# A change to a kernel

A Trainium2 kernel in raw Bass. Each change is traced through the code before it is run; then its result is given, and at the end why.

## The inputs

From the reference program:

~~~python
D_MODEL = 1024
BATCH = 1
SEQ = 256
DEPTH = 2
BLOCK_Q = 128
EPS = 1e-6
MLA_HEADS = 6
MLA_Q_LORA = 384
MLA_KV_LORA = 256
MLA_NOPE = 64
MLA_ROPE = 32
MLA_V = 64
ROPE_THETA = 10000.0
DSA_HEADS = 5
DSA_DIM = 64
IDX_HEADS = 8
IDX_DIM = 64
DSA_TOPK = 256
SB_HEADS = 5
SB_DIM = 64
REL_BUCKETS = 32
REL_MAX_DIST = 128
D_FF = -(-8 * D_MODEL // (3 * 256)) * 256
PLE_DIM = 256
MIX_WIDTH = MLA_HEADS * MLA_V + DSA_HEADS * DSA_DIM + SB_HEADS * SB_DIM
IN_SPLITS = (MLA_Q_LORA, MLA_KV_LORA, MLA_ROPE,
             DSA_HEADS * DSA_DIM, DSA_DIM, DSA_DIM,
             IDX_HEADS * IDX_DIM, IDX_DIM, IDX_HEADS,
             SB_HEADS * SB_DIM, SB_HEADS * SB_DIM, SB_HEADS * SB_DIM)
D_IN = sum(IN_SPLITS)
N_A = DEPTH // 2
N_B = DEPTH - N_A
HEAD_DIM = 64
MIX_WIDTH_2 = D_MODEL
MEM_HEADS = 4
MEM_WIDTH = MEM_HEADS * HEAD_DIM
MEM_LEN = 256
CONV_CH = MIX_WIDTH_2 - MEM_WIDTH
CONV_K = 3
NSA_HEADS = CONV_CH // HEAD_DIM
NSA_KV_GROUPS = 2
N_BRANCH = 3
CMP_LEN = 32
def setup_inputs(seed=0):
    out = dict(first_inputs(seed))
    for name, value in second_inputs(seed + 1).items():
        if name != "x":
            out[name + "_2"] = value
    return out
def setup_inputs(seed=0):
    import zlib
    import numpy as np
    out = dict(_drawn_inputs(seed))
    spreads = {}
    factors = {'mla_q_norm': 4.439,
     'mla_kv_norm': 2.727,
     'ple_norm': 2.896,
     'b_q_gain_2': 7.959,
     'kv_norm_2': 3.014,
     'k_gain_2': 7.137,
     'cmp_pos_2': 3.652,
     'mem_norm_2': 7.323,
     'mem_q_gain_2': 8.0,
     'mem_k_gain_2': 8.0}
    for name, (base, spread) in spreads.items():
        noise = np.random.default_rng([zlib.crc32(name.encode()), seed]).standard_normal(out[name].shape)
        drawn = base * np.exp(spread * noise) if base else spread * noise
        out[name] = __import__('jax').numpy.asarray(drawn.astype(out[name].dtype))
    for name, factor in factors.items():
        out[name] = (out[name] * factor).astype(out[name].dtype)
    return out
~~~

## The kernel

This version passes the check below. Parts that the changes do not touch are left out, as marked.

~~~python
from contextlib import ExitStack
import numpy as np
import concourse.bass as bass
from concourse import mybir
ALU = mybir.AluOpType
ACT = mybir.ActivationFunctionType
F32 = mybir.dt.float32
F32R = mybir.dt.float32r
AX_X = mybir.AxisListType.X
P = 128
D = 1024
S = 256
NT = S // P
KD = D // P
# ... lines 15 to 21 left out
FF1 = 2816
# ... lines 23 to 38 left out
FF2 = 4 * D
# ... lines 40 to 51 left out
def wide(name, layer, n):
    out = []
    for c0 in range(0, n, 512):
# ... lines 55 to 107 left out
PIECES, FIRST = plan()
# ... lines 109 to 120 left out
SPREAD = [("attn", 0), ("ffn", 0), ("ple", 0), ("attn", 1), ("ffn", 1), ("ple", 1), ("final", 0), ("mix", 0),
# ... lines 122 to 171 left out
def gains(name, k):
    return [COLS[name] + j for j in range(k)]
def ffn_places(p, blocks, per_up):
# ... lines 175 to 180 stand in the diff
        n = np.arange(S)
        big = 16 + (np.log(np.maximum(n, 1).astype(np.float32) / np.float32(16))
                    / np.float32(np.log(far / 16)) * np.float32(16)).astype(np.int32)
        bucket = np.where(n < 16, n, np.minimum(big, 31))
        for j in range(512):
            o[bucket[255 - j] if j <= 255 else BUCKETS, which, j] = 1.0
    return o
def bass_two_blocks(nc, weights, x_in, p_in, cols_in, consts_in, onehot_in, tables_in, final_in, mem_in,
                    w2_in, out):
    ctx = ExitStack()
    with ctx:
# ... lines 192 to 199 left out
        xs = sb("xs", [P, NT, D])
# ... lines 201 to 222 left out
        work = sb("work", [P, WORK])
        PS = [ctx.enter_context(nc.psum_tensor(f"ps{i}", [P, 512], F32)) for i in range(8)]
# ... lines 225 to 269 left out
        gact = take(2, 512)
        hid = take(2, 512)
# ... lines 272 to 329 left out
        acc, diag, spread = PbF[:, 0:S], PbF[:, S:2 * S], PTbF[:, 0:S]
        acc2 = PbF[:, 2 * S:4 * S].rearrange("p (k s) -> p k s", k=2)
        sbL = [LbF[:, 0:384], LbF[:, 384:768], PbF[:, 0:384], PbF[:, 384:768], PTbF[:, 384:768]]
# ... lines 333 to 339 stand in the diff
            s_done l_done e_done pt_done pte_done o_done o_evac
            tok0_done ix_s ix_r ix_a m_ready tm_ready sb_z sb_a sb_l sb_s sb_nl sb_e
# ... lines 342 to 344 left out
            tok_a tok_d iq_a blk_done dkk_ready dk_t dk_a rt_d lss_mm lss_in cat_t cat_a cat_d sb_r mk_ready zsq zeroed kvc_ready co_done cv_ev gel_x gel_sq gel_u gel_e gat_e""".split()
        E = {n: sem(n) for n in names}
        raw_in = [sem(f"raw_in{i}") for i in range(RR)]
        block = ctx.enter_context(nc.Block())
        class Unit:
# ... lines 350 to 352 left out
            def place(self, T):
                return PS[T % 4 if self.bank is None else self.bank]
            def moves(self, T):
                src = self.place(T)[0:self.w, 0:len(self.srcs) * S].rearrange("p (b s) -> p b s", s=S)
# ... lines 357 to 359 left out
        def plain(src, c0, blocks, dst, gain=None, bank=None):
            return [Unit([(lambda t, c=c0 + P * (b + j): src[:, t, c:c + P], P) for j in range(2)],
                         dst[:, b:b + 2, :], P, gain, bank=None if bank is None else bank + b // 2)
                    for b in range(0, blocks, 2)]
# ... lines 364 to 455 left out
        def _(sp):
# ... lines 457 to 459 left out
            def load(p0, p1):
                for p in range(p0, p1):
# ... lines 462 to 466 left out
                    for c0, wr in ranges:
                        src = weights[name][layer, k0 * P:(k0 + nk) * P, c0:c0 + wr].rearrange("(k p) n -> p k n", p=P)
# ... lines 469 to 500 left out
            for t in range(NT):
                sp.wait_ge(E["out_ready"], t + 1)
                sp.dma_start(out[t * P:t * P + P, :], xs[:, t, :]).then_inc(E["out_done"], 16)
# ... lines 504 to 510 stand in the diff
                pool.wait_ge(E["g_chain"], n["chain"])
            def sums(m):
                if NORMS[m] in RESTS:
                    pool.wait_ge(E["xlo"], RESTS[NORMS[m]])
                for q in range(1, KD // 2):
                    pool.wait_ge(E["sq_done"], KD * m + 2 * q + 2)
                    link(nc.gpsimd.tensor_tensor(acc2, sq[:, 0:2, :] if q == 1 else acc2, sq[:, 2 * q:2 * q + 2, :], ALU.add))
                nc.gpsimd.tensor_tensor(acc, acc2[:, 0, :], acc2[:, 1, :], ALU.add).then_inc(E["acc_done"], 1)
# ... lines 519 to 522 left out
            def norm(name):
                sums(NORM[name])
                factors(NORM[name])
            def rsqrt_lora(l):
# ... lines 527 to 529 left out
                for s, w in enumerate((MLA_Q, MLA_KV)):
                    pair = slice(NT * s, NT * s + NT)
# ... lines 532 to 534 left out
                for s in range(2):
                    pair = slice(NT * s, NT * s + NT)
                    i = nc.gpsimd.tensor_tensor(rstd[:, pair], rstd[:, pair], nrs[:, m, :], ALU.mult)
                i.then_inc(E["lrs_ready"], 1)
            def head_rsqrt(c0, m):
                n["hn"] += 1
                pool.wait_ge(E["hn_sq"], n["hn"])
                c = slice(c0, c0 + m)
                link(nc.gpsimd.tensor_scalar(hms[:, c], hss[:, c], 1.0 / HD, EPS, ALU.mult, ALU.add))
                nc.gpsimd.tensor_tensor(hrs[:, c], hms[:, c], expo[:, 0:m], ALU.pow).then_inc(E["hn_r"], 1)
            def compressed_rows():
                pool.wait_ge(E["tt_a"], 3)
                pool.wait_ge(E["tt_d"], 2)
                for w in range(2):
                    for g in range(NSA_G):
                        src = cmpT[:, NSA_G * w + g, :].rearrange("p (c l e) -> p l c e", l=8, e=2)[:, :, :, 0]
                        for half in range(2):
                            pos = COLS[("cmp_pos_2", w)] + 8 * half
                            i = nc.gpsimd.tensor_tensor(flat[:, w, 8 * half:8 * half + 8, g, :],
                                                        src[:, :, half:half + NCMP],
                                                        col[:, pos:pos + 8].unsqueeze(2).broadcast_to([P, 8, NCMP]), ALU.add)
                i.then_inc(E["flat_ready"], 1)
            def values_apart():
                pool.wait_ge(E["kvc_ready"], 1)
                link(nc.gpsimd.memset(vdiag, 0.0))
                for a in range(NSA_H):
# ... lines 561 to 572 stand in the diff
            link(nc.gpsimd.memset(expo[:, :], -0.5))
            norm(("attn", 0))
            for l in range(DEPTH):
# ... lines 576 to 578 left out
                for a in range(DSA_H):
                    J = l * (MLA_H + DSA_H) + MLA_H + a
                    if a >= 2:
                        pool.wait_ge(E["l_done"], NT * (J - 1))
                    nc.gpsimd.tensor_tensor(Tsel[:, a % 2, 0:S], Tdsa[:, a, 0:S], selm[:, 0:S], ALU.add)
# ... lines 584 to 590 stand in the diff
                    link(nc.gpsimd.tensor_scalar(ms[:, 0:NT], ss[:, 0:NT], 1.0 / D, EPS, ALU.mult, ALU.add))
                    nc.gpsimd.tensor_tensor(mrs[:, :], ms[:, 0:NT], expo[:, 0:NT], ALU.pow).then_inc(E["mrs_ready"], 1)
                m = NORM[("attn", 1) if l == 0 else ("final", 0)]
                sums(m)
                factors(m)
            sums(NORM["mix", 0])
            head_rsqrt(0, DEPTH * NT * MEM_H)
# ... lines 598 to 604 stand in the diff
            compressed_rows()
            head_rsqrt(16, NT * 8)
            link(nc.gpsimd.memset(gel4, 0.0))
            nc.gpsimd.memset(kcT, 0.0)
            nc.gpsimd.memset(tflat[:, 0:768], 0.0).then_inc(E["zeroed"], 1)
            head_rsqrt(0, NT * 4)
            head_rsqrt(8, NSA_G)
            values_apart()
# ... lines 613 to 619 stand in the diff
                act.wait_ge(E["a_chain"], n["chain"])
            def split_upto(limit):
                while n["split"] < min(limit, len(PIECES)):
                    p = n["split"]
# ... lines 624 to 628 left out
                    n["split"] += 1
            def split_half(p, half):
                assert n["split"] == p
# ... lines 632 to 636 left out
                if half:
                    i.then_inc(E["hi_ready"], 1)
                    n["split"] += 1
# ... lines 640 to 647 left out
            def low_rank(l, bank, blocks, gain):
                for j, b in enumerate(blocks):
                    nc.scalar.activation(hT[:, 0, b, :], PS[bank][:, S * j:S * j + S], ACT.Copy,
                                         scale=col[:, gain[j]:gain[j] + 1]).then_inc(E["xhi"], 1)
                for j, b in enumerate(blocks):
                    nc.scalar.activation(sqb[:, b, :], PS[bank][:, S * j:S * j + S], ACT.Square).then_inc(E["lsq_done"], 1)
            def index_score():
                X = n["X"]
                act.wait_ge(E["ix_s"], X + 1)
                if X >= 2:
                    act.wait_ge(E["ix_a"], X - 1)
                nc.scalar.activation(Tsel[:, X % 2, :], PS[6 + X % 2][:, 0:384], ACT.Relu).then_inc(E["ix_r"], 1)
                n["X"] += 1
            def stick_abs(i):
                act.wait_ge(E["sb_z"], n["B"] + i + 1)
                nc.scalar.activation(sbL[i], PS[i % 2][:, 0:384], ACT.Abs, scale=HD ** -0.5).then_inc(E["sb_a"], 1)
            def stick_logs():
                act.wait_ge(E["sb_a"], n["B"] + SB_H)
# ... lines 666 to 670 left out
            def stick_weights(i):
                act.wait_ge(E["sb_s"], n["B"] + i + 1)
# ... lines 673 to 758 left out
            def heads(l):
# ... lines 760 to 773 left out
                def rounded_pair(k0):
                    n["tr"] += 1
                    act.wait_ge(E["tr_done"], n["tr"])
# ... lines 777 to 799 left out
                n["G"] += len(groups(jobs))
            def rounded_T(kn, dst, gain, at=0):
                for k in range(kn):
                    if k % 2 == 0:
                        n["tr"] += 1
                        act.wait_ge(E["tr_done"], n["tr"])
# ... lines 806 to 828 left out
            def spread_out(name, func):
                act.wait_ge(E["r_mm"], SPREAD.index(name) + 1)
                bank = PS[7] if name[0] == "ple" else PS[3]
                nc.scalar.activation(spread, bank[:, S:2 * S], func).then_inc(E["R_ready"], 1)
            def evac_units(units):
                for u in units:
                    if n["T"] % 2 == 0:
                        act.wait_ge(E["tt_done"], n["T"] + 1)
# ... lines 837 to 841 left out
            def wide_evac(stage, width, dst, factor, after_=lambda: None, ahead_=True):
                p = FIRST[stage]
                for c0 in range(0, width, 512):
# ... lines 845 to 857 left out
                    if c0 == 0:
# ... lines 859 to 862 left out
                    n["wide"] += 1
            def attention(jobs):
# ... lines 865 to 881 left out
                n["O"] += len(jobs)
                n["G"] += len(groups(jobs))
            def mlp(stage, name, blocks, func, gated):
                p = FIRST[stage]
                per_up = 2 if gated else 1
                ups, downs = ffn_places(p, blocks, per_up)
                for c in range(blocks):
                    F = n["F"]
                    b = c % 2
                    if c == 0 and not gated:
                        split_upto(ups[0] + RH)
                    if c == 0 and gated:
# ... lines 894 to 907 stand in the diff
                            act.wait_ge(E["ff_hid"], F - 1)
                        nc.scalar.activation(gact[:, b, :], PS[2 * b][:, :], func).then_inc(E["ff_sg"], 1)
                    split_upto(ups[c] + per_up + RH - 1)
                    act.wait_ge(E["ff_hid"], F + 1)
                    if c >= 2:
                        act.wait_ge(E["piece_used"], downs[c - 2] + 1)
                    nc.scalar.activation(hT[:, 0, 2 * b:2 * b + 2, :], hid[:, b, :].rearrange("p (k s) -> p k s", k=2),
                                         ACT.Copy).then_inc(E["ff_hi"], 1)
# ... lines 916 to 921 stand in the diff
                nc.scalar.activation(rrows[0:NSA_H, 1, :], PS[1][0:NSA_H, :], ACT.Copy).then_inc(E["tab_ev"], 1)
            act.wait_ge(E["col_in"], 16)
            for l in range(DEPTH):
# ... lines 925 to 935 left out
                prepared(("ffn", l), range(KD))
# ... lines 937 to 943 left out
                mlp(("ffn1", l), ("ffn", l), FF1 // 256, ACT.Silu, True)
# ... lines 945 to 994 left out
            def head_squares(dsts):
                act.wait_ge(E["wide_a"], n["wide"])
                act.wait_ge(E["wide_d"], n["wide"])
# ... lines 998 to 1000 left out
            def key_rows():
# ... lines 1002 to 1021 left out
                act.wait_ge(E["tt_done"], n["T"])
                head_squares([(q8F[:, 0:1024], z1[:, :, 0:512])])
            def last_heads():
# ... lines 1025 to 1040 left out
                def rounded_pair(k0):
                    n["tr"] += 1
                    act.wait_ge(E["tr_done"], n["tr"])
# ... lines 1044 to 1124 left out
            def first_mixing():
# ... lines 1126 to 1132 left out
                act.wait_ge(E["r_mm"], SPREAD.index(("mix", 0)) + 1)
                nc.scalar.activation(along2, PS[3][:, S:2 * S], ACT.Square)
                nc.scalar.activation(along1, PS[3][:, S:2 * S], ACT.Copy).then_inc(E["R_ready"], 1)
# ... lines 1136 to 1154 left out
                act.wait_ge(E["tr_done"], n["tr"])
# ... lines 1156 to 1167 left out
                n["O"] += MEM_H
# ... lines 1169 to 1181 left out
            for l in range(DEPTH):
# ... lines 1183 to 1189 left out
                prepared(("mlp", l), range(KD))
                split_upto(p + 4 + RH)
                mlp(("ffn2", l), ("mlp", l), FF2 // 256, ACT.Relu, False)
                if l == 0:
                    for d in range(KD):
                        act.wait_ge(E["h_v"], KD * NORM[("mix", 1)] + d + 1)
                        nc.scalar.activation(xT[:, 0, place(("kv", 1), d), :], h[:, d, :], ACT.Copy,
                                             scale=col[:, COLS[("kv_norm_2", None)] + d:COLS[("kv_norm_2", None)] + d + 1]
                                             ).then_inc(E["xhi"], 1)
                        squared(("mix", 1), d)
        @block.vector
        def _(dve):
            n = dict(chain=0, split=0, x=0, wide=0, T=0, J=0, B=0, X=0, F=0, G=0, O=0, R=0)
            def link(ins):
                n["chain"] += 1
                ins.then_inc(E["d_chain"], 1)
                dve.wait_ge(E["d_chain"], n["chain"])
            def split_upto(limit):
                while n["split"] < min(limit, len(PIECES)):
                    p = n["split"]
# ... lines 1210 to 1215 left out
                    n["split"] += 1
            def split_quarter(p, part):
                assert n["split"] == p
# ... lines 1219 to 1222 left out
                c = slice(w * part, w * part + w)
                i = nc.vector.tensor_tensor(w_lo[:, p % RH, c], raw[:, p % RR, c], w_hi[:, p % RH, c].bitcast(F32), ALU.subtract)
                if part == 3:
                    i.then_inc(E["lo_ready"], 1)
                    n["split"] += 1
# ... lines 1228 to 1246 left out
            def bank_done(stage, q):
                if q < KD // 2 - 1:
                    dve.wait_ge(E["y_done"], (KD // 2 - 1) * ENDS.index(stage) + q + 1)
# ... lines 1250 to 1276 left out
            def evac_units(units):
                for u in units:
                    if n["T"] % 2 == 1:
                        dve.wait_ge(E["tt_done"], n["T"] + 1)
# ... lines 1281 to 1303 left out
                    nc.vector.tensor_scalar(dst[:, 1, c0:c0 + w], PS[5 + 2 * (n["wide"] % 2)][:, 0:w], by, None,
                                            ALU.mult).then_inc(E["wide_d"], 1)
# ... lines 1306 to 1384 left out
            def low_rank(l, bank, blocks, gain):
                dve.wait_ge(E["lsq_done"], 5 * l + blocks[-1] + 1)
# ... lines 1387 to 1391 left out
            def along_tokens(dst, src):
                nc.vector.tensor_tensor(dst, src, spread[0:src.shape[0], :], ALU.mult).then_inc(E["rt_d"], 1)
            def two_along(dst, bank):
                nc.vector.tensor_tensor(dst, PS[bank][:, :].rearrange("p (b s) -> p b s", b=2),
                                        spread.unsqueeze(1).broadcast_to([P, 2, S]), ALU.mult).then_inc(E["rt_d"], 1)
            def index_score():
                X = n["X"]
                a = X % IDX_H
                dve.wait_ge(E["ix_r"], X + 1)
                if a:
                    dve.wait_ge(E["ix_a"], X)
# ... lines 1403 to 1412 left out
            def index_mask():
                dve.wait_ge(E["ix_a"], n["X"])
# ... lines 1415 to 1429 left out
            def stick_relu(i):
                dve.wait_ge(E["sb_a"], n["B"] + i + 1)
                nc.vector.tensor_scalar(sbN[i], PS[i % 2][:, 0:384], 0.0, -1.0, ALU.max, ALU.mult
                                        ).then_inc(E["sb_r"], 1)
            def stick_logs(i):
                dve.wait_ge(E["sb_r"], n["B"] + SB_H)
                dve.wait_ge(E["sb_l"], n["B"] + i + 1)
# ... lines 1437 to 1443 left out
            def mixing(l):
# ... lines 1445 to 1463 left out
                dve.wait_ge(E["R_ready"], SPREAD.index(("attn", l)) + 1)
# ... lines 1465 to 1554 left out
            def heads(l):
# ... lines 1556 to 1633 left out
                n["J"] += NJ
                n["O"] += NJ
            def mlp(stage, name, blocks, gated):
# ... lines 1637 to 1648 stand in the diff
                            dve.wait_ge(E["R_ready"], SPREAD.index(name) + 1)
                        nc.vector.tensor_tensor(gact[:, b, :].rearrange("p (j s) -> p j s", j=2),
# ... lines 1651 to 1657 stand in the diff
                    else:
                        dve.wait_ge(E["ff_sg"], F + 1)
# ... lines 1660 to 1666 stand in the diff
                                            hid[:, b, :].rearrange("p (k s) -> p k s", k=2),
                                            hT[:, 0, 2 * b:2 * b + 2, :].bitcast(F32), ALU.subtract
                                            ).then_inc(E["ff_lo"], 1)
                    split_upto(ups[c] + per_up + RH)
                    if 0 < c < blocks - 1:
                        split_upto(downs[c - 1] + 1 + RH)
                    n["F"] += 1
            def gated_residual(l, name, use):
                stage = ("ple_gate", l)
                dve.wait_ge(E["R_ready"], SPREAD.index(("ple", l)) + 1)
# ... lines 1677 to 1685 left out
                def gates(q):
                    bank_done(stage, q)
                    nc.vector.tensor_tensor(sigT[:, 2 * q:2 * q + 2, :], PS[q][:, :].rearrange("p (k s) -> p k s", k=2),
                                            spread.unsqueeze(1).broadcast_to([P, 2, S]), ALU.mult
# ... lines 1690 to 1779 left out
            def last_heads():
# ... lines 1781 to 1816 left out
                def gated(f, a, branch):
# ... lines 1818 to 1847 left out
                for i in range(NL):
# ... lines 1849 to 1892 left out
                    if i == 11:
# ... lines 1894 to 1899 left out
                        nc.vector.tensor_reduce(hss[:, 8:8 + NSA_G], sq2, AX_X, ALU.add).then_inc(E["hn_sq"], 1)
# ... lines 1901 to 1946 left out
            def first_mixing():
# ... lines 1948 to 1952 left out
                dve.wait_ge(E["wide_a"], n["wide"])
                dve.wait_ge(E["wide_d"], n["wide"])
# ... lines 1955 to 1968 left out
                def product(j):
                    if j == 0:
                        nc.vector.memset(vconv[:, :, 0:2], 0.0)
                        dve.wait_ge(E["R_ready"], SPREAD.index(("mix", 0)) + 1)
# ... lines 1973 to 1975 left out
                def third(j):
                    dve.wait_ge(E["piece_used"], p + 3 * j + 3)
                    nc.vector.tensor_tensor(bconv[:, 2 * j:2 * j + 2, :], two(CONV_BANKS[j][2]),
                                            along1.unsqueeze(1).broadcast_to([P, 2, S]), ALU.mult).then_inc(E["cv_ev"], 1)
# ... lines 1980 to 2052 left out
            dve.wait_ge(E["R_ready"], SPREAD.index(("final", 0)) + 1)
# ... lines 2054 to 2062 left out
            dve.wait_ge(E["wide_a"], n["wide"])
            dve.wait_ge(E["wide_d"], n["wide"])
            for l in range(DEPTH):
                if l == 0:
# ... lines 2067 to 2070 left out
                    for m in range(DEPTH):
                        i = nc.vector.tensor_reduce(hss[:, 8 * m:8 * m + 8],
                                                    LbF[:, 512 * m:512 * m + 512].rearrange("p (a d) -> p a d", d=HD), AX_X, ALU.add)
# ... lines 2074 to 2076 left out
                    for m in range(DEPTH):
                        i = nc.vector.tensor_tensor(kmem[:, m, :, :].rearrange("p t (a d) -> p t a d", d=HD),
                                                    mkv[m][:, :, 0:MEM_W].rearrange("p t (a d) -> p t a d", d=HD),
                                                    hrs[:, 8 * m:8 * m + 8].rearrange("p (t a) -> p t a", t=NT).unsqueeze(3)
                                                    .broadcast_to([P, NT, MEM_H, HD]), ALU.mult)
# ... lines 2082 to 2087 left out
                residual(("w_out", l), GAIN["mlp", l], ("mlp", l))
                mean(("mlp", l))
                if l == 0:
                    on_diagonal(("mlp", 0))
                mlp(("ffn2", l), ("mlp", l), FF2 // 256, False)
                if l == 0:
                    residual(("ffn2", 0), ("kv_norm_2", None), ("kv", 1))
            m = NORM["mlp", 1] % 2
            dve.wait_ge(E["rstd_ready"], NORM["mlp", 1] + 1)
            link(nc.vector.tensor_tensor(rinv[:, 0, :], nrs[:, m, :], nrs[:, m, :], ALU.mult))
            dve.wait_ge(E["rows_ev"], 2)
            for t in range(NT):
# ... lines 2100 to 2103 left out
                for c in range(2):
                    x = xs[:, t, 512 * c:512 * c + 512]
                    i = nc.vector.scalar_tensor_tensor(x, PS[4 + 2 * t + c][:, :], rinv[:, 0, t:t + 1], x, op0=ALU.mult,
                                                       op1=ALU.add)
# ... lines 2108 to 2114 stand in the diff
                return hT[:, part_, k, :]
            def banks_free():
                for name, v in (("xlo", n["x"]), ("wide_a", n["wide"]), ("wide_d", n["wide"]), ("tt_a", (n["T"] + 1) // 2),
                                ("tt_d", n["T"] // 2), ("e_done", NT * n["J"]), ("pte_done", n["J"]),
                                ("o_evac", n["G"]), ("ix_r", n["X"]), ("sb_e", n["B"]), ("ff_hid", n["F"])):
# ... lines 2120 to 2124 left out
            def by_tokens(out_, x, k, t, w, kk, c0, c1, start, stop):
                tok = slice(t * P, t * P + P)
                nc.tensor.matmul(out_, x(0, k)[:, tok], w[0][:, kk, c0:c1], start=start, stop=False)
                nc.tensor.matmul(out_, x(0, k)[:, tok], w[1][:, kk, c0:c1], start=False, stop=False)
                return nc.tensor.matmul(out_, x(1, k)[:, tok], w[0][:, kk, c0:c1], start=False, stop=stop)
            def by_weights(bank, j, x, k, w, kk, c0, start, stop):
                c = slice(c0, c0 + P)
                out_ = bank[:, j * S:j * S + S]
# ... lines 2133 to 2138 stand in the diff
                    for t in range(NT):
                        n["xsr"] += 1
                        pe.wait_ge(E["xs_ready"], n["xsr"])
# ... lines 2142 to 2159 left out
            def along(name):
                pe.wait_ge(E["diag_ready"], SPREAD.index(name) + 1)
# ... lines 2162 to 2165 left out
            def units(list_):
                for u in list_:
                    U = n["T"]
                    if U >= 4:
                        pe.wait_ge(E["tt_a" if U % 2 == 0 else "tt_d"], (U - 4) // 2 + 1)
                    for j, (src, ws) in enumerate(u.srcs):
                        for t in range(NT):
                            i = nc.tensor.transpose(u.place(U)[0:ws, j * S + t * P:j * S + t * P + P], src(t), ident)
                    i.then_inc(E["tt_done"], 1)
                    n["T"] += 1
            def units_moved():
                pe.wait_ge(E["tt_a"], (n["T"] + 1) // 2)
                pe.wait_ge(E["tt_d"], n["T"] // 2)
            def wide_product(stage, width, use, fresh=True, averaged=None, between_=lambda k: None,
                             after_=lambda: None, releasing=False):
                p, x = FIRST[stage], ring(use)
                for c0 in range(0, width, 512):
                    w = min(512, width - c0)
                    b = 4 + 2 * (n["wide"] % 2)
                    if n["wide"] >= 2:
                        pe.wait_ge(E["wide_a"], n["wide"] - 1)
                        pe.wait_ge(E["wide_d"], n["wide"] - 1)
                    for k in range(KD):
                        kk, nk = k - PIECES[p][2], PIECES[p][3]
# ... lines 2190 to 2193 left out
                        ws = slot(p)
# ... lines 2195 to 2209 left out
            def last_rows(p, ks):
                ws = slot(p)
# ... lines 2212 to 2217 left out
            def last_blocks(p, x, ks, base):
                ws = slot(p)
# ... lines 2220 to 2224 left out
            def tall_piece(p, x, ks, base, first):
                ws = slot(p)
                for kk, k in enumerate(ks):
                    for d in range(KD):
                        i = by_weights(PS[base + d // 2], d % 2, x, k, ws, kk, P * d, first and kk == 0, False)
                i.then_inc(E["piece_used"], 1)
            def tall_product(stage, use, base, between_=lambda i: None):
                p, x = FIRST[stage], ring(use)
                for i in range(KD // 2):
# ... lines 2234 to 2236 left out
                    if i < KD // 2 - 1:
                        tall_piece(p + i, x, (2 * i, 2 * i + 1), base, i == 0)
                    else:
                        last_blocks(p + i, x, (2 * i, 2 * i + 1), base)
                    between_(i)
                n["x"] += KD
            def lora_half(stage, k0, kn, base, w, half):
                p = FIRST[stage]
                pe.wait_ge(E["lo_ready"], p + 1)
                ws = slot(p)
                for k in range(kn):
                    pe.wait_ge(E["xlo"], n["x"] + k0 + k + 1)
                    for t in range(NT):
                        i = by_tokens(PS[base + t][:, 0:w], hidden, k0 + k, t, ws, k, w * half, w * half + w,
                                      k == 0, k == kn - 1)
                return i
            def mlp(stage, name, blocks, gated):
                p = FIRST[stage]
                per_up = 2 if gated else 1
                ups, downs = ffn_places(p, blocks, per_up)
                x = ring(name)
                def up(c):
                    F = n["F"]
# ... lines 2260 to 2267 stand in the diff
                            i = nc.tensor.transpose(PS[1 + 2 * (k // 4)][:, (k % 4) * P:(k % 4) * P + P],
                                                    h[:, k, P * t:P * t + P], ident)
                        i.then_inc(E["rows_T"], 1)
                    for which in range(per_up):
                        q = ups[c] + which
                        pe.wait_ge(E["lo_ready"], q + 1)
                        ws = slot(q)
                        if c == 0 and which == 0:
                            for k in range(KD):
                                x_block(k)
                                for j in range(2):
                                    i = by_weights(PS[2 * b], j, x, k, ws, k, j * P, k == 0, k == KD - 1)
# ... lines 2280 to 2287 stand in the diff
                        i.then_inc(E["piece_used"], 1)
                        if c == 0 and gated:
                            if which == 0:
# ... lines 2291 to 2293 left out
                        if c == 1 and not gated and name in SPREAD:
                            along(name)
                    n["F"] += 1
                def down(c, F):
                    q = downs[c]
                    pe.wait_ge(E["lo_ready"], q + 1)
                    pe.wait_ge(E["ff_lo"], F + 1)
                    ks = (2 * (c % 2), 2 * (c % 2) + 1)
                    if name == ("mlp", 1):
                        if c == blocks - 1:
                            last_rows(q, ks)
                            return
                        ws = slot(q)
                        for kk, k in enumerate(ks):
                            for t in range(NT):
                                for half in range(2):
                                    i = by_tokens(PS[4 + 2 * t + half][:, :], hidden, k, t, ws, kk, 512 * half,
                                                  512 * half + 512, c == 0 and kk == 0, False)
                        i.then_inc(E["piece_used"], 1)
                    elif c == blocks - 1:
# ... lines 2314 to 2316 left out
                F0 = n["F"]
                for c in range(blocks):
                    up(c)
                    if c:
                        if c == 1 and gated:
# ... lines 2322 to 2327 stand in the diff
                def scores(i):
                    job, J = jobs[i], J0 + i
# ... lines 2330 to 2372 left out
                n["G"] += len(groups(jobs))
            def row_block(p, x, bank, j, c, rows=P):
                ws, out_ = slot(p), bank[0:rows, j * S:j * S + S]
# ... lines 2376 to 2381 left out
            def index_score():
                X = n["X"]
                a = X % IDX_H
                if X >= 2:
                    pe.wait_ge(E["ix_r"], X - 1)
# ... lines 2387 to 2393 left out
            def stick_z(l, i):
# ... lines 2395 to 2399 left out
                nc.tensor.matmul(bank[:, S:384], allT[r, k, P:S], allT[r, q, P:S], start=False, stop=False,
                                 skip_group_check=True)
                nc.tensor.matmul(bank[:, 0:P], ident_r, mask, start=False, stop=True, skip_group_check=True)
                return nc.tensor.matmul(bank[:, S:384], ident_r, mask, start=False, stop=True, skip_group_check=True)
            def stick_first(l, i):
                if i >= 2:
                    pe.wait_ge(E["sb_r"], n["B"] + i - 1)
                stick_z(l, i).then_inc(E["sb_z"], 1)
            def stick_second(l, i):
                pe.wait_ge(E["sb_nl"], n["B"] + i + 1)
                if i < 2:
                    pe.wait_ge(E["sb_r"], n["B"] + SB_H)
                else:
                    pe.wait_ge(E["sb_e"], n["B"] + i - 1)
# ... lines 2414 to 2417 left out
                nc.tensor.matmul(bank[:, S:384], tri, nl[:, S:384], start=False, stop=True,
                                 skip_group_check=True).then_inc(E["sb_s"], 1)
# ... lines 2420 to 2434 left out
            def mixing(l):
# ... lines 2436 to 2438 left out
                for k in range(KD):
                    kk, nk = k - PIECES[p][2], PIECES[p][3]
# ... lines 2441 to 2443 left out
                    ws = slot(p)
# ... lines 2445 to 2491 left out
                pe.wait_ge(E["R_ready"], SPREAD.index(("attn", l)) + 1)
# ... lines 2493 to 2543 left out
                pe.wait_ge(E["ix_r"], n["X"])
# ... lines 2545 to 2560 left out
                pe.wait_ge(E["sb_e"], n["B"] + SB_H)
# ... lines 2562 to 2582 left out
            def heads(l):
# ... lines 2584 to 2614 left out
                def out_rows(i, u0, u1):
# ... lines 2616 to 2618 left out
                    ws = slot(p + i)
                    for u in range(u0, u1):
                        kk, d = u // KD, u % KD
# ... lines 2622 to 2654 left out
                n["G"] += len(groups(jobs))
            def last_heads():
# ... lines 2657 to 2723 left out
                def out_rows(i, u0, u1):
# ... lines 2725 to 2727 left out
                    ws = slot(p + i)
                    for u in range(u0, u1):
                        kk, d = u // KD, u % KD
# ... lines 2731 to 2733 left out
                def compressed(i):
                    if i == 4:
                        pe.wait_ge(E["flo"], 2)
                    if 4 <= i < 8:
                        if i == 6:
                            pe.wait_ge(E["wide_a"], n["wide"])
                            pe.wait_ge(E["wide_d"], n["wide"])
# ... lines 2741 to 2794 left out
                def between_(k):
# ... lines 2796 to 2801 left out
                    if k == 5:
                        pe.wait_ge(E["qn_ready"], 3)
                        pe.wait_ge(E["wide_a"], n["wide"])
                        pe.wait_ge(E["wide_d"], n["wide"])
# ... lines 2806 to 2835 left out
            def first_mixing():
# ... lines 2837 to 2839 left out
                def half(q, j):
                    ws = slot(p + q)
# ... lines 2842 to 2881 left out
                pe.wait_ge(E["wide_a"], n["wide"])
                pe.wait_ge(E["wide_d"], n["wide"])
# ... lines 2884 to 2897 left out
                pe.wait_ge(E["R_ready"], SPREAD.index(("mix", 0)) + 1)
# ... lines 2899 to 2937 left out
            for l in range(DEPTH):
# ... lines 2939 to 2943 left out
                ws = slot(p)
                for kk in range(PLE // P):
                    for d in range(KD):
                        if kk == 0 and d % 2 == 0:
                            pe.wait_ge(E["h_v"], KD * NORM["ffn", l] + d + 2)
# ... lines 2949 to 2951 left out
                pe.wait_ge(E["ff_hid"], n["F"])
                def between_(i):
                    if i == 1:
                        stats(("ple", l))
                    if i == 2:
                        along(("ple", l))
                        if l == DEPTH - 1:
                            pe.wait_ge(E["mem_in"], 16)
                            for k in range(KD):
                                if k == 6:
                                    pe.wait_ge(E["R_ready"], SPREAD.index(("ple", l)) + 1)
# ... lines 2963 to 3032 left out
~~~

## The check

Each version is built for the chip and then run in the instruction-level simulator with its race detector on. The run must end, and the outputs must be finite and agree with the reference within bounds. A version can fail by a data race, a semaphore race, a deadlock, NaN or inf, wrong values, a read of memory that it has not written, or a refusal by the build. The simulator fills memory that was never written with NaN and refuses most reads of bytes that still belong to an earlier tile.

## Change 1, to the kernel above

~~~diff
--- before.py
+++ after.py
@@ -175,6 +175,8 @@
     ups = [p] + [p + per_up + (per_up + 1) * (c - 1) for c in range(1, blocks)]
     downs = [p + per_up * 2 + (per_up + 1) * c for c in range(blocks - 1)] + [p + (per_up + 1) * blocks - 1]
     return ups, downs
+def twice(name, c):
+    return c >= (4 if name == ("mlp", 1) else 2)
 def one_hot():
     o = np.zeros((BUCKETS + 1, 2, 512), np.float32)
     for which, far in enumerate((128, 1024)):
@@ -333,7 +335,7 @@
         sbN = [xflat[:, 384 * i:384 * i + 384] for i in range(SB_H)]
         names = """cst_in ident_in col_in onehot_in p_in_s rows_out toep_in out_done hi_ready lo_ready piece_used
             h_v sq_done acc_done st_mm ms_ready rstd_ready diag_ready r_mm R_ready y_done x_free plo phi pp_ev sg_in sg_out
-            ff_g ff_sg ff_r ff_hid ff_hi ff_lo rows_T rows_ev out_ready
+            ff_g ff_gs ff_us ff_sg ff_r ff_hid ff_hi ff_lo rows_T rows_ev out_ready
             lsq_done lrs_ready msq_done mrs_ready mtr_done
             xs_ready tr_done xhi xlo h_init tab_mm tab_ev toep_ready flipped
             wide_a wide_d tt_done tt_a tt_d dup_ready rope_ready
@@ -504,7 +506,7 @@
             sp.wait_ge(E["out_done"], 32)
         @block.gpsimd
         def _(pool):
-            n = dict(chain=0, hn=0, F=0)
+            n = dict(chain=0, hn=0, F=0, gs=0)
             def link(ins):
                 n["chain"] += 1
                 ins.then_inc(E["g_chain"], 1)
@@ -561,12 +563,17 @@
                     rr = slice(32 * (a % 4), 32 * (a % 4) + 32)
                     i = nc.gpsimd.tensor_copy(vdiag[rr, a, :], kvc[rr, NSA_G + a // HPG, :])
                 i.then_inc(E["vd_ready"], 1)
-            def scaled_units(blocks, spreads):
-                pool.wait_ge(E["R_ready"], spreads)
+            def scaled_units(name, blocks, gated):
+                pool.wait_ge(E["R_ready"], SPREAD.index(name) + 1)
                 for c in range(blocks):
                     F = n["F"]
+                    g = gact[:, c % 2, :].rearrange("p (j s) -> p j s", j=2)
+                    if gated and twice(name, c):
+                        n["gs"] += 1
+                        pool.wait_ge(E["ff_gs"], n["gs"])
+                        nc.gpsimd.tensor_tensor(g, g, spread.unsqueeze(1).broadcast_to([P, 2, S]), ALU.mult
+                                                ).then_inc(E["ff_g"], 1)
                     pool.wait_ge(E["ff_sg"], F + 1)
-                    g = gact[:, c % 2, :].rearrange("p (j s) -> p j s", j=2)
                     nc.gpsimd.tensor_tensor(g, g, spread.unsqueeze(1).broadcast_to([P, 2, S]), ALU.mult
                                             ).then_inc(E["ff_r"], 1)
                     n["F"] += 1
@@ -584,7 +591,7 @@
                     nc.gpsimd.tensor_tensor(Tsel[:, a % 2, S:384], Tdsa[:, a, P:S], selm[:, S:384],
                                             ALU.add).then_inc(E["tm_ready"], 1)
                 norm(("ffn", l))
-                scaled_units(FF1 // 256, SPREAD.index(("ffn", l)) + 1)
+                scaled_units(("ffn", l), FF1 // 256, True)
                 norm(("ple", l))
                 if l == DEPTH - 1:
                     pool.wait_ge(E["msq_done"], NT)
@@ -598,7 +605,7 @@
             factors(NORM["mix", 0])
             head_rsqrt(0, NT * MEM_H)
             norm(("mlp", 0))
-            scaled_units(FF2 // 256, SPREAD.index(("mlp", 0)) + 1)
+            scaled_units(("mlp", 0), FF2 // 256, False)
             norm(("mix", 1))
             head_rsqrt(0, 2 * NT * NSA_G)
             head_rsqrt(8, NT * MEM_H)
@@ -613,7 +620,7 @@
             norm(("mlp", 1))
         @block.scalar
         def _(act):
-            n = dict(chain=0, split=0, tr=4, wide=0, T=0, J=0, B=0, X=0, F=0, G=0, O=0)
+            n = dict(chain=0, split=0, tr=4, wide=0, T=0, J=0, B=0, X=0, F=0, G=0, O=0, us=0)
             def link(ins):
                 n["chain"] += 1
                 ins.then_inc(E["a_chain"], 1)
@@ -894,14 +901,19 @@
                         split_upto(ups[0] + 1 + RH)
                     if c == 0 and name in SPREAD:
                         spread_out(name, ACT.Copy if gated else ACT.Square)
-                    if name == ("mlp", 1) and c in (3, 5):
-                        act.wait_ge(E["rows_T"], (c - 1) // 2)
+                    if name == ("mlp", 1) and c in (2, 3):
+                        act.wait_ge(E["rows_T"], c - 1)
                         for j in range(2):
-                            i = nc.scalar.activation(xs[:, (c - 3) // 2, 512 * j:512 * j + 512], PS[1 + 2 * j][:, :], ACT.Copy)
+                            i = nc.scalar.activation(xs[:, c - 2, 512 * j:512 * j + 512], PS[1 + 2 * j][:, :], ACT.Copy)
                         i.then_inc(E["rows_ev"], 1)
                     if gated:
                         act.wait_ge(E["ff_g"], F + 1)
                         nc.scalar.activation(gact[:, b, :], gact[:, b, :], func).then_inc(E["ff_sg"], 1)
+                    elif twice(name, c):
+                        n["us"] += 1
+                        act.wait_ge(E["ff_us"], n["us"])
+                        act.wait_ge(E["ff_hid"], F - 1)
+                        nc.scalar.activation(gact[:, b, :], hid[:, b, :], func).then_inc(E["ff_sg"], 1)
                     else:
                         act.wait_ge(E["piece_used"], ups[c] + 1)
                         if F >= 2:
@@ -916,6 +928,8 @@
                     split_upto(ups[c] + per_up + RH)
                     if c:
                         split_upto(downs[c - 1] + 1 + RH)
+                    if gated and twice(name, c):
+                        n["us"] += 1
                     n["F"] += 1
             def tables_out():
                 act.wait_ge(E["tab_mm"], 1)
@@ -1637,12 +1651,20 @@
                 p = FIRST[stage]
                 per_up = 2 if gated else 1
                 ups, downs = ffn_places(p, blocks, per_up)
+                def sums(dst, base):
+                    for j in range(2):
+                        i = nc.vector.tensor_reduce(dst[:, S * j:S * j + S], PS[base + j][:, :].rearrange("p (w s) -> p s w", w=2),
+                                                    AX_X, ALU.add)
+                    return i
                 for c in range(blocks):
                     F = n["F"]
                     b = c % 2
                     if c == 0 and not gated:
                         split_upto(ups[0] + RH)
-                    if gated:
+                    if gated and twice(name, c):
+                        dve.wait_ge(E["piece_used"], ups[c] + 1)
+                        sums(gact[:, b, :], 0).then_inc(E["ff_gs"], 1)
+                    elif gated:
                         dve.wait_ge(E["piece_used"], ups[c] + 1)
                         if c == 0:
                             split_upto(ups[0] + 1 + RH)
@@ -1651,7 +1673,13 @@
                                                 PS[2 * b][:, :].rearrange("p (j s) -> p j s", j=2),
                                                 spread.unsqueeze(1).broadcast_to([P, 2, S]), ALU.mult
                                                 ).then_inc(E["ff_g"], 1)
+                    if not gated and twice(name, c):
+                        dve.wait_ge(E["piece_used"], ups[c] + 1)
+                        sums(hid[:, b, :], 2 * b).then_inc(E["ff_us"], 1)
                     split_upto(ups[c] + per_up + RH - 1)
+                    if gated and twice(name, c):
+                        dve.wait_ge(E["piece_used"], ups[c] + 2)
+                        sums(hid[:, b, :], 2).then_inc(E["ff_us"], 1)
                     if name in SPREAD:
                         n["R"] += 1
                         dve.wait_ge(E["ff_r"], n["R"])
@@ -1660,7 +1688,8 @@
                     dve.wait_ge(E["piece_used"], ups[c] + per_up)
                     if F >= 2:
                         dve.wait_ge(E["ff_lo"], F - 1)
-                    nc.vector.tensor_tensor(hid[:, b, :], gact[:, b, :], PS[2 * b + per_up - 1][:, :], ALU.mult
+                    nc.vector.tensor_tensor(hid[:, b, :], gact[:, b, :],
+                                            hid[:, b, :] if twice(name, c) else PS[2 * b + per_up - 1][:, :], ALU.mult
                                             ).then_inc(E["ff_hid"], 1)
                     dve.wait_ge(E["ff_hi"], F + 1)
                     nc.vector.tensor_tensor(hT[:, 1, 2 * b:2 * b + 2, :],
@@ -2108,7 +2137,7 @@
                 i.then_inc(E["out_ready"], 1)
         @block.tensor
         def _(pe):
-            n = dict(x=0, wide=0, T=0, J=0, B=0, X=0, F=0, G=0, O=0, xsr=0)
+            n = dict(x=0, wide=0, T=0, J=0, B=0, X=0, F=0, G=0, O=0, xsr=0, gs=0)
             def ring(use):
                 return lambda part_, k: xT[:, part_, place(use, k), :]
             def hidden(part_, k):
@@ -2133,6 +2162,11 @@
                 nc.tensor.matmul(out_, w[0][:, kk, c], x(0, k), start=start and j == 0, stop=False, skip_group_check=True)
                 nc.tensor.matmul(out_, w[0][:, kk, c], x(1, k), start=False, stop=False, skip_group_check=True)
                 return nc.tensor.matmul(out_, w[1][:, kk, c], x(0, k), start=False, stop=stop, skip_group_check=True)
+            def by_weights_twice(bank, x, k, w, kk, c0, start, stop):
+                c = slice(c0, c0 + P)
+                nc.tensor.matmul(bank[:, :].rearrange("p (w s) -> p w s", w=2), w[0][:, kk, c], x(slice(0, 2), k), start=start,
+                                 stop=False, skip_group_check=True)
+                return nc.tensor.matmul(bank[:, 0:S], w[1][:, kk, c], x(0, k), start=False, stop=stop, skip_group_check=True)
             def to_T(kn, src, wait_xs=True):
                 banks_free()
                 if wait_xs:
@@ -2260,8 +2294,10 @@
                     b = c % 2
                     if c >= 2:
                         pe.wait_ge(E["ff_hid"], F - 1)
-                    if name == ("mlp", 1) and c in (3, 5):
-                        t = (c - 3) // 2
+                    if name == ("mlp", 1) and c == 4:
+                        pe.wait_ge(E["rows_ev"], 2)
+                    if name == ("mlp", 1) and c in (2, 3):
+                        t = c - 2
                         if t:
                             pe.wait_ge(E["rows_ev"], t)
                         for k in range(KD):
@@ -2280,8 +2316,16 @@
                         else:
                             if c == 1 and which == 1:
                                 pe.wait_ge(E["R_ready"], SPREAD.index(name) + 1)
+                            base = 2 * which if gated else 2 * b
+                            if twice(name, c) and gated and c == 2 and which:
+                                pe.wait_ge(E["ff_hid"], F)
+                            elif twice(name, c) and gated and c > 2:
+                                pe.wait_ge(E["ff_us" if which else "ff_gs"], n["gs"] + c - 2)
                             for j in range(2):
                                 for k in range(KD):
+                                    if twice(name, c):
+                                        i = by_weights_twice(PS[base + j], x, k, ws, k, j * P, k == 0, k == KD - 1)
+                                        continue
                                     i = by_weights(PS[2 * b + which], j, x, k, ws, k, j * P, k == 0, k == KD - 1)
                                 if c == 1 and j == 0 and not gated:
                                     stats(name)
@@ -2322,6 +2366,8 @@
                             pe.wait_ge(E["pp_ev"], name[1] + 1)
                         down(c - 1, F0 + c - 1)
                 down(blocks - 1, F0 + blocks - 1)
+                if gated:
+                    n["gs"] += blocks - 2
                 n["x"] += KD
             def attention(jobs):
                 J0 = n["J"]
~~~

### Trace

1. Hunks in order.
- `twice(name, c)`: true from c=4 for ("mlp",1), otherwise from c=2.
- New semaphores `ff_gs`, `ff_us`; counters `gs` (pool), `us` (act), `gs` (pe).
- Pool `scaled_units(name, blocks, gated)`: for doubled gated blocks it waits `ff_gs`, multiplies `gact` by `spread`, and increments `ff_g`.
- ACT: row evacuation moves from c in (3,5) to (2,3), banks 1 and 3. Doubled ungated blocks read `hid` after `ff_us`.
- DVE: `sums` reduces two banks into `gact` or `hid`. The product takes `hid` as its second input for doubled blocks.
- PE: `by_weights_twice`, new banks `base + j`, waits on `ff_gs`/`ff_us`, transposes at c=2,3, and a `rows_ev` wait at c=4.

2. Arithmetic of `by_weights_twice`. The first matmul puts w_hi·x_hi in columns 0:256 and w_hi·x_lo in 256:512 of one bank, which is 512 fp32, one full bank. The second adds w_lo·x_hi to 0:256. `start` at k==0 clears the bank once, and each j has its own bank. `sums` adds column s to column 256+s through "p (w s) -> p s w". The result equals the old three products. `x(slice(0, 2), k)` gives [128,2,256], matching the output view. The second half gets no `stop`, but PSUM's last_mm has no effect per the Trainium skill's PSUM page, and the calls carry `skip_group_check`.

3. Operands of the new instructions. DVE reduce: one PSUM input, fp32 output in SBUF, partition start 0. Pool multiply: `gact` and `spread` are in SBUF. ACT reads `hid` in SBUF. All are legal for these engines.

4. Gated banks (`ffn`, 11 blocks, per_up 2). c=0 uses banks 0 and 1, c=1 uses 2 and 3. At c=2 the gate goes to 0,1: `pe.wait_ge(E["ff_hid"], F - 1)` means block 0's product is done, so both are free. The up product goes to 2,3 after `ff_hid` ≥ F, so block 1 is done. At c=3 the gate waits `ff_gs` ≥ gs+1 and up waits `ff_us` ≥ gs+1, the sums of block 2. At c=10 both wait gs+8. DVE gives nine increments per layer (c=2..10), and `n["gs"] += blocks - 2` adds 9. Layer 1 therefore starts at 9 on both sides. No bank is overwritten early.

5. Ungated banks. c uses 2b and 2b+1, guarded by `ff_hid` ≥ F-1. For ("mlp",0) at c=3, bank 3 had held the spread. Pool passed `R_ready` before `ff_r`, and DVE's product 0 needs `ff_r`, so that bank is read. For ("mlp",1), c=4 waits `rows_ev` ≥ 2, so banks 1 and 3 are evacuated before c=4 and c=5 write them.

6. Do the moved rows deadlock? PE at c=2 transposes t=0 and increments `rows_T` to 1, then ACT at c=2 copies and gives `rows_ev` 1. PE at c=3 waits for 1, and ACT copies again at `rows_T` 2. ACT's end-of-block split for block 2 needs down(1), which PE issues after up(2) and before up(3). No cycle appears. `stats` body is left out; DVE's `mean(("mlp", l))` precedes `mlp`, so if that is the reader, block 0's `ff_hid` covers bank 3 at c=2.

7. Count of `ff_us`. Gated: 9 per layer, 18 in all. ACT adds 1 for each without waiting, so ("mlp",0) at c=2 waits 19, which is DVE's next increment. Its 14 and then 12 more match.

8. `ff_g` now has two incrementing engines. Blocks 0 and 1 come from DVE, 2 to 10 from Pool. Pool reaches block 2 only after `ff_sg` of block 1, which follows `ff_g` 2. Layer 1's block 0 on DVE follows `ff_hid` 11. Each count has one possible source, so no semaphore race arises.

9. Can `sums(hid[:, b, :], ...)` overwrite `hid[b]` before the lo subtract of block c-2 has read it, given that the `ff_lo` wait now stands after it? PE's down(c-2) waits `ff_lo` for that block before up(c) begins. DVE waits `piece_used` of up(c) before the sums. That chain closes it. ACT's read is behind DVE's own `ff_hi` wait.

10. Next is the read of `hid` by the product, after DVE itself wrote it. Ungated first: `sums(...).then_inc(E["ff_us"], 1)`, then ACT waits `ff_us` and produces `ff_sg`. DVE then waits `ff_r` (Pool, after `ff_sg`) or `ff_sg` itself. The write is complete before the product, so that path holds.

11. Gated, layer 0, c=2 (F=2, b=0). DVE issues:
- wait `piece_used` ≥ ups[2]+1; `sums(gact[:, 0, :], 0)`, `ff_gs`=1.
- splits.
- wait `piece_used` ≥ ups[2]+2; `sums(hid[:, 0, :], 2)`, `ff_us`=1.
- wait `ff_r` ≥ 3; wait `piece_used` ≥ ups[2]+2; wait `ff_lo` ≥ 1.
- `tensor_tensor(hid[:, b, :], gact[:, b, :], hid[:, b, :])`.
Does any of those three waits imply completion of the hid sums? `ff_r` 3 comes from Pool after `ff_sg` 3, from ACT after `ff_g` 3, from Pool after `ff_gs` 1. That chain starts at the gact sums, before the hid sums were issued. `piece_used` had already been met before the sums, and `ff_lo` ≥ 1 belongs to block 0. ACT in the gated branch only does `n["us"] += 1`, with no wait. The only waiter on `ff_us` here is PE at c=3, and nothing from it returns to DVE before this product.

12. Does the DVE queue itself order it? The Trainium skill's VectorE page says the drain does not make a same-engine read-after-write safe: a following op can read the tail of a just-written tile stale, and AWS's compiler treats such a pair as needing a semaphore. The kernel's own `link` helper waits on `d_chain` for such pairs. The second reduce writes `hid[:, 0, 256:512]` immediately before the product; no instruction stands between them, and the intervening waits can already be satisfied. The access is unordered for c=2..10 in both layers.

13. Weighing. Bank reuse, counts, progress and arithmetic hold in the printed lines. The gated `hid` sums followed by the product that reads `hid` on the same engine have no covering wait. The missing edge is in the program on every schedule, so the race detector should meet it first at block 2 of ("ffn",0). The forecast is a data race; wrong values would only be a consequence of it.

Verdict before the run: it fails with a data race (chance of passing: 8 in 100).

### Result

The version failed with a data race.

~~~text
RaceCondition: Single-core race (core 0)
READ(work) without proper synchronization with prior op WRITE(work) which is DVE instruction #240, but this READ is only synchronized with DVE instructions through #238.
Prior Instruction I-3331 : DVE TensorReduce wait:S[piece_used]>=26 out=[dt.float32@work_set+1024:[[15744, 128], [1, 256]]] in=[dt.float32@ps2_set:[[512, 128], [1, 256], [256, 2]]] op=AluOpType.add axis=AxisListType.X 
Current Instruction I-3336 : DVE TensorTensor wait:S[ff_lo]>=1 out=[dt.float32@work_set+1024:[[15744, 128], [1, 512]]] in=[dt.float32@work_set:[[15744, 128], [1, 512]], dt.float32@work_set+1024:[[15744, 128], [1, 512]]] op=AluOpType.mult  update:S[ff_hid]++1
~~~

## Trying a fix

Step 11 found it: the product I-3336 reads `hid[:, 0, :]` in `work`, last written by the second `sums` reduce I-3331 (DVE #240, bank `ps2_set` plus one likely elided), but is synchronized only through #238. A DVE wait on `ff_us` must cover each doubled block.

~~~diff
--- before.py
+++ after.py
@@ -1214,5 +1214,5 @@
         @block.vector
         def _(dve):
-            n = dict(chain=0, split=0, x=0, wide=0, T=0, J=0, B=0, X=0, F=0, G=0, O=0, R=0)
+            n = dict(chain=0, split=0, x=0, wide=0, T=0, J=0, B=0, X=0, F=0, G=0, O=0, R=0, us=0)
             def link(ins):
                 n["chain"] += 1
@@ -1689,4 +1689,7 @@
                     if F >= 2:
                         dve.wait_ge(E["ff_lo"], F - 1)
+                    if twice(name, c):
+                        n["us"] += 1
+                        dve.wait_ge(E["ff_us"], n["us"])
                     nc.vector.tensor_tensor(hid[:, b, :], gact[:, b, :],
                                             hid[:, b, :] if twice(name, c) else PS[2 * b + per_up - 1][:, :], ALU.mult
~~~

The wait makes both `hid` reduces complete before the product reads and overwrites `hid`. Its count follows DVE's own increments, nine per gated layer, then 14 and 12, so it cannot stall, and the next increment comes after the wait. No tile or semaphore is added. The remaining risk is a hidden second fault in the ungated doubled blocks, the moved row transposes or a left-out reader of banks 1 and 3. Chance of passing: 83 in 100.

The patched version passed the check.

The run confirms that the wait closes the race; the patched version was not run on a chip. It cures the fault and gives up nothing of the change. The cause misreads two points. `out=[dt.float32@work_set+1024` with `[1, 256]` is the first reduce of the hid sums, and nothing is elided. "must cover each doubled block" is too wide: by step 10 the ungated blocks were already ordered, so there the wait only keeps the count.

## Why change 1 failed

The deciding rule: a same-engine read-after-write on DVE needs a wait or an explicit drain, and by the Trainium skill's VectorE page the DRAIN after every DVE op does not make it safe. Before the change the product took its second input from the up bank, `PS[2 * b + per_up - 1]`, which PE wrote and the `piece_used` wait covered. `hid` was then only the output. The page measured stale tail columns between consecutive ops.

The trace in hindsight. The forecast was right, and by the real cause. Step 11 decided it by following `ff_r` back to `ff_gs` and finding no return from `ff_us`; step 12 supplied the same-engine rule. With c=2 the message's 26 puts `ups[2]` at 24; the piece numbers in `FIRST` are not printed, so that value is read from the message. The `ff_us` totals of 9 per gated layer, 14 and 12 also hold.

Step 12 dwelt on the second reduce. The message names the first, with the same missing wait.

Step 6 left the body of `stats` open as unprinted. The patched version keeps those lines and passes, which settles it for the simulator only. The trace named no second fault, and the run showed none.

To carry over. When a change makes an engine store an operand in SBUF that the same engine reads later, check that an explicit drain stands between them, or that at least one wait before the read traces back to an increment on that store or on a later compute instruction of that engine. Do this for every branch, since a round trip through another engine may cover one branch and start too early in the other.
